# A change to a kernel

A Trainium2 kernel in raw Bass. Each change is traced through the code before it is run; then its result is given, and at the end why.

## The inputs

From the reference program:

~~~python
D_MODEL = 1024
BATCH = 1
SEQ = 512
DEPTH = 1
SB_HEADS = 8
SB_HEAD_DIM = 64
SB_WIDTH = SB_HEADS * SB_HEAD_DIM
SB_BLOCK = 128
GLA_HEADS = 4
GLA_DK = 64
GLA_DV = 128
GLA_KW = GLA_HEADS * GLA_DK
GLA_VW = GLA_HEADS * GLA_DV
GLA_RANK = 16
GLA_TAU = 16.0
GLA_CHUNK = 64
D_FF = 2816
CONV_WIDTH = 3
EPS = 1e-6
IN_SIZES = (SB_WIDTH, SB_WIDTH, SB_WIDTH,
            GLA_KW, GLA_KW, GLA_VW, GLA_VW,
            GLA_RANK,
            D_MODEL, D_MODEL)
IN_TOTAL = sum(IN_SIZES)
DEPTH_2 = 2
GRID_W = 64
POOL_WINDOWS = (2, 4, 8, 16)
N_POOL_GROUPS = 4
POOL_GROUP_DIM = D_MODEL // 8
POOL_DIM = N_POOL_GROUPS * POOL_GROUP_DIM
ATT_HEADS = 8
ATT_KV_HEADS = 2
ATT_HEAD_DIM = D_MODEL // 16
ATT_Q_DIM = ATT_HEADS * ATT_HEAD_DIM
ATT_KV_DIM = ATT_KV_HEADS * ATT_HEAD_DIM
Q_BLOCK = 128
ROPE_THETA = 10000.0
EVEN_IN_DIM = POOL_DIM + ATT_Q_DIM + 2 * ATT_KV_DIM
EVEN_MIX_DIM = POOL_DIM + ATT_Q_DIM
MLSTM_HEADS = 8
MLSTM_QK_DIM = D_MODEL // 16
N_GATES = 4 * MLSTM_HEADS
def setup_inputs(seed=0):
    out = dict(first_inputs(seed))
    for name, value in second_inputs(seed + 1).items():
        if name != "x":
            out[name + "_2"] = value
    return out
def setup_inputs(seed=0):
    import zlib
    import numpy as np
    out = dict(_drawn_inputs(seed))
    spreads = {}
    factors = {'norm_mix_g': 2.862,
     'b_gate': 8.0,
     'b_alpha': 3.321,
     'gla_norm_g': 7.572,
     'norm_ffn_g': 3.556,
     'conv_b': 8.0,
     'ev_b_pool_2': 5.955,
     'ev_q_gain_2': 8.0,
     'ev_k_gain_2': 8.0,
     'od_conv_b_2': 24.249}
    for name, (base, spread) in spreads.items():
        noise = np.random.default_rng([zlib.crc32(name.encode()), seed]).standard_normal(out[name].shape)
        drawn = base * np.exp(spread * noise) if base else spread * noise
        out[name] = __import__('jax').numpy.asarray(drawn.astype(out[name].dtype))
    for name, factor in factors.items():
        out[name] = (out[name] * factor).astype(out[name].dtype)
    return out
~~~

## The kernel

This version passes the check below. Parts that the changes do not touch are left out, as marked.

~~~python
from contextlib import ExitStack
import math
import numpy as np
import concourse.bass as bass
from concourse import mybir
F = mybir.dt.float32
R = mybir.dt.float32r
ALU = mybir.AluOpType
ACT = mybir.ActivationFunctionType
AX_X = mybir.AxisListType.X
P = 128
T = 512
TB = T // P
D = 1024
KT = D // P
FF = 2816
HALF = FF // P // 2
# ... lines 18 to 26 left out
for _name, _w in (("norm_mix", KT), ("b_gate", 16), ("b_alpha", 2), ("gla_g", 4), ("norm_ffn", KT),
                  ("conv_w", 3 * 22), ("conv_b", 22), ("norm_final", KT), ("c", KT), ("ada_b", 96),
# ... lines 29 to 44 left out
WIDTH = {"F": 2048, "T": 2048, "KV": 2048, "S": 1024, "B": 1024, "D": HALF * P}
STAGES = [("sb_q", "F", 2), ("sb_k", "F", 2), ("sb_v", "T", 2),
          ("g_q", "F", 1), ("g_k", "F", 1),
          ("g_v", "T", 2), ("g_r", "F", 2), ("g_a", "S", 1), ("gates", "F", 8), ("branch", "B", 8),
          ("out", "F", 4), ("up0", "F", HALF), ("down0", "D", KT), ("up1", "F", HALF), ("down1", "D", KT),
          ("pool_u", "F", 2), ("att_q", "F", 2), ("att_kv", "KV", 1), ("att_out", "F", 4),
          ("e_up0", "F", HALF), ("e_down0", "D", KT), ("e_up1", "F", HALF), ("e_down1", "D", KT),
          ("ml_qk", "F", 4), ("ml_v", "T", 4), ("ml_g", "S", 1), ("ml_o", "F", 4), ("ml_out", "F", 4),
          ("o_up0", "F", HALF), ("o_down0", "D", KT), ("o_up1", "F", HALF), ("o_down1", "D", KT)]
C0, KIND, COUNT = {}, {}, {}
_c = 0
for _name, _k, _cnt in STAGES:
    C0[_name], KIND[_name], COUNT[_name] = _c, _k, _cnt
# ... lines 58 to 64 left out
def end_of(stage):
    return C0[stage] + COUNT[stage]
def build(nc, xT, w2048, w1024, w1408, ada, par_d, cst_d, gla_d, rope_d, pool_d, outT):
    with ExitStack() as ctx:
        def sb(name, shape, dt=F):
# ... lines 70 to 72 left out
        h = sb("h", [P, KT, T])
        xh, xl = sb("xh", [P, KT, T], R), sb("xl", [P, KT, T], R)
        raw = sb("raw", [P, 2, 2048])
        wh, wl = sb("wh", [P, 2, 2048], R), sb("wl", [P, 2, 2048], R)
        zh, zl = sb("zh", [P, HALF, T], R), sb("zl", [P, HALF, T], R)
        par, cst = sb("par", [P, PAR_W]), sb("cst", [P, CST_W])
        mod = sb("mod", [P, 2, 48])
        cond = sb("cond", [P, KT])
        small = sb("small", [P, 256])
        arena = sb("arena", [P, 28, T])
        pairs = ctx.enter_context(nc.psum_tensor("pairs", [P, 4, T], F))
        aux = ctx.enter_context(nc.psum_tensor("aux", [P, 4, T], F))
# ... lines 85 to 91 left out
        hi_done, lo_done = sem("hi_done"), sem("lo_done")
# ... lines 93 to 97 left out
        def chunk_loop(eng, stage, body, lo=0, hi=None):
            c0 = C0[stage]
            c, end = c0 + lo, c0 + (COUNT[stage] if hi is None else hi)
            while c < end and c < 2:
                body(c, c % 2, c - c0)
                c += 1
            pairs_n = (end - c) // 2
            if pairs_n > 1:
                with eng.Fori(0, pairs_n) as i:
                    body(i * 2 + c, c % 2, i * 2 + (c - c0))
                    body(i * 2 + (c + 1), (c + 1) % 2, i * 2 + (c + 1 - c0))
            elif pairs_n == 1:
                body(c, c % 2, c - c0)
                body(c + 1, (c + 1) % 2, c + 1 - c0)
            c += 2 * pairs_n
            if c < end:
                body(c, c % 2, c - c0)
        def is_static(c):
            return isinstance(c, int)
# ... lines 117 to 150 left out
        def square(a, name, g, tiles, slot):
            if not (is_static(g) and g < 2):
# ... lines 153 to 160 left out
        def square_add(v, name, g, slot):
            w = SQ_GROUPS[name][1]
            v.wait_ge(sq_done, g + 1)
            if not (is_static(g) and g < 1):
                v.wait_ge(sq_acc, g)
            v.tensor_tensor(SQ_ACC[:, 0:w, :], SQ_ACC[:, 0:w, :], SQ[slot][:, 0:w, :], ALU.add).then_inc(sq_acc, 1)
        def norm_act(a, name):
# ... lines 168 to 174 left out
            elif name == "n_e1":
                for k in range(KT):
# ... lines 177 to 185 left out
            _, shift = norm_cols(name)
            m = n if n < 2 else n - 1
            for k in range(KT):
                a.wait_ge(xn_done, KT * m + k + 1)
                if shift is None:
                    a.activation(xh[:, k, :], XN[:, k % 2, :], ACT.Copy).then_inc(xh_done, 1)
                else:
                    a.activation(xh[:, k, :], XN[:, k % 2, :], ACT.Identity, bias=shift(k)).then_inc(xh_done, 1)
        def norm_pe(p, name):
            n = NORM_OF[name]
            groups, w = SQ_GROUPS[name]
            if n:
                p.wait_ge(rstd_done, n)
            p.wait_ge(consts, 32)
            p.wait_ge(sq_acc, SQ_BASE[name] + groups)
            for i in range(w):
                mm = p.matmul(aux[:, 0, :], cm("ones"), SQ_ACC[:, i, :], start=(i == 0), stop=(i == w - 1))
            mm.then_inc(sq_sum, 1)
        def norm_dve(v, name):
            n = NORM_OF[name]
            scale, shift = norm_cols(name)
            if name == "n_mix":
                square_zero(v, name)
                for i in range(4):
                    square_add(v, name, i, i % 2)
            v.wait_ge(rstd_done, n + 1)
            if name == "n_final":
                square_zero(v, "n_e1")
                for k in range(KT + 1):
                    if k < KT:
                        v.scalar_tensor_tensor(h[:, k, :], h[:, k, :], scale(k), RSTD, ALU.mult, ALU.mult
                                               ).then_inc(h_final, 1)
                    if k:
                        square_add(v, "n_e1", SQ_BASE["n_e1"] + k - 1, (k - 1) % 2)
                return
            m = n if n < 2 else n - 1
            for k in range(KT + 1):
                if k < KT:
                    if k >= 2:
                        v.wait_ge(x_ready, KT * m + k - 1)
                    v.scalar_tensor_tensor(XN[:, k % 2, :], h[:, k, :], scale(k), RSTD, ALU.mult, ALU.mult
                                           ).then_inc(xn_done, 1)
                if k:
                    v.wait_ge(xh_done, KT * m + k)
                    src, dst = XN[:, (k - 1) % 2, :], xl[:, k - 1, :]
                    hi = xh[:, k - 1, :].bitcast(F)
                    if shift is None:
                        v.tensor_tensor(dst, src, hi, ALU.subtract).then_inc(x_ready, 1)
                    else:
                        v.scalar_tensor_tensor(dst, src, shift(k - 1), hi, ALU.add, ALU.subtract
                                               ).then_inc(x_ready, 1)
        def hi_part(a, c, slot):
            a.wait_ge(raw_full[slot], c * 8 + (16 if slot == 0 else 8))
# ... lines 239 to 244 stand in the diff
                p.wait_ge(*ready)
            passes = ((wh, 0), (wl, 0), (wh, 1))
            def first(c, slot, l):
                p.wait_ge(lo_done, c + 1)
                if not (is_static(c) and c < 2):
                    p.wait_ge(drained, c - 1)
                for k in range(KT):
                    p.wait_ge(x_ready, KT * norm + k + 1)
                    for m in range(2):
                        for w, part in passes:
                            at = k * 256 + m * P
                            mm = p.matmul(pairs[:, 2 * slot + m, :], w[:, slot, at:at + P], (xh, xl)[part][:, k, :],
                                          start=(k == 0 and w is wh and part == 0), stop=(k == KT - 1 and part == 1))
                mm.then_inc(mm_done, 1)
                ada_step_pe(c, slot, l)
            def ada_step_pe(c, slot, l):
                if stage in ADA_OF:
                    ada_pe(p, l + (ADA_OF[stage] - 1), 1 - ada_slot(stage, slot), 0 if ADA_OF[stage] < ADA_N else 1)
            def body(c, slot, l):
                p.wait_ge(lo_done, c + 1)
                if not (is_static(c) and c < 2):
                    p.wait_ge(drained, c - 1)
                src = (zh, zl) if stage in ("att_out", "ml_out") else (xh, xl)
                if kind in ("F", "KV"):
                    for m in range(2 if kind == "F" else 1):
                        for k in range(KT):
                            for w, part in passes:
                                at = k * 256 + m * P
                                mm = p.matmul(pairs[:, 2 * slot + m, :], w[:, slot, at:at + P], src[part][:, k, :],
                                              start=(k == 0 and w is wh and part == 0),
                                              stop=(k == KT - 1 and part == 1))
                if kind in ("T", "KV"):
                    n = 256 if kind == "T" else P
                    for tb in range(TB):
                        if kind == "T":
                            dst = pairs[:, 2 * slot + tb // 2, (tb % 2) * 256:(tb % 2) * 256 + 256]
                        else:
                            dst = pairs[:, 2 * slot + 1, tb * P:(tb + 1) * P]
                        for k in range(KT):
                            for w, part in passes:
                                at = k * 256 + (0 if kind == "T" else P)
                                mm = p.matmul(dst, src[part][:, k, tb * P:(tb + 1) * P], w[:, slot, at:at + n],
                                              start=(k == 0 and w is wh and part == 0),
                                              stop=(k == KT - 1 and part == 1))
                if kind in ("S", "B", "D"):
                    src = (xh, xl) if kind == "S" else (zh, zl)
                    tiles = {"S": [range(KT)], "B": [range(4), range(4, 8)], "D": [range(HALF)]}[kind]
                    for m, ks in enumerate(tiles):
                        for k in ks:
                            for w, part in passes:
                                mm = p.matmul(pairs[:, 2 * slot + m, :], w[:, slot, k * P:(k + 1) * P],
                                              src[part][:, k, :],
                                              start=(k == ks[0] and w is wh and part == 0),
                                              stop=(k == ks[-1] and part == 1))
                mm.then_inc(mm_done, 1)
                ada_step_pe(c, slot, l)
            if norm is None:
                chunk_loop(p, stage, body)
            else:
                chunk_loop(p, stage, first, hi=1)
                chunk_loop(p, stage, body, lo=1)
        def hi_only(a, stage):
            last = 1 if end_of(stage) == N_CHUNKS else 0
            norm = NORM_OF_STAGE.get(stage)
            def body(c, slot, l):
                hi_part(a, c + 1, 1 - slot)
                if norm:
                    w = SQ_GROUPS[norm][1]
                    a.wait_ge(drained, c + 1)
                    square(a, norm, l + SQ_BASE[norm], h[:, bass.ds(l * w, w), :], slot)
            chunk_loop(a, stage, body, hi=COUNT[stage] - last)
        def drain_copy(v, stage, dst, scale=1.0):
            def body(c, slot, l):
                v.wait_ge(mm_done, c + 1)
                src = pairs[:, 2 * slot:2 * slot + 2, :]
                if KIND[stage] == "T":
                    src = src.rearrange("p b (t n) -> p (b t) n", n=256)
                v.tensor_scalar(dst(l), src, scale, None, ALU.mult).then_inc(drained, 1)
# ... lines 323 to 328 stand in the diff
                    if gate is None:
                        v.tensor_tensor(tile, pairs[:, 2 * slot:2 * slot + 1, :], tile, ALU.add).then_inc(drained, 1)
                    else:
                        v.scalar_tensor_tensor(tile, pairs[:, 2 * slot:2 * slot + 1, :], gate(l), tile,
                                               ALU.mult, ALU.add).then_inc(drained, 1)
                elif gate is None:
                    tile = h[:, bass.ds(l * 2, 2), :]
                    v.tensor_tensor(tile, pairs[:, 2 * slot:2 * slot + 2, :], tile, ALU.add).then_inc(drained, 1)
                else:
                    for m in range(2):
                        tile = h[:, bass.ds(l * 2 + m, 1), :]
                        ins = v.scalar_tensor_tensor(tile, pairs[:, 2 * slot + m:2 * slot + m + 1, :],
                                                     gate(l * 2 + m), tile, ALU.mult, ALU.add)
                    ins.then_inc(drained, 1)
            norm = NORM_OF_STAGE.get(stage)
            def body_add(c, slot, l):
                body(c, slot, l)
                square_add(v, norm, l + (SQ_BASE[norm] - 1), 1 - slot)
            if norm:
                square_zero(v, norm)
                chunk_loop(v, stage, body, hi=1)
# ... lines 350 to 355 stand in the diff
        a_copied, conv_done, act_done = s("a_copied"), s("conv_done"), s("act_done")
        hid_done, hid_hi, conv_step = s("hid_done"), s("hid_hi"), s("conv_step")
        APAD = arena[:, 0:4, :].rearrange("p a b -> p (a b)")
        apad = [APAD[:, i * 1024:i * 1024 + T + 2] for i in range(2)]
        CONV = arena[:, 4:6, :]
        ACTV = arena[:, 6:8, :]
        HID = arena[:, 8:10, :]
        def up_act(a, stage):
            first = stage in ("up0", "up1")
            n0 = UP_N[stage] * HALF
            def last(c, slot, l):
                body(c, slot, l, ahead=False)
            def body(c, slot, l, ahead=True):
                a.wait_ge(mm_done, c + 1)
                f = l + n0
                if first:
                    a.activation(apad[slot][:, 2:T + 2], pairs[:, 2 * slot, :], ACT.Copy).then_inc(a_copied, 1)
                    if ahead:
                        hi_part(a, c + 2, slot)
                    a.wait_ge(conv_done, f + 1)
                    a.activation(ACTV[:, slot, :], CONV[:, slot, :], ACT.Gelu_apprx_tanh).then_inc(act_done, 1)
                else:
                    a.activation(ACTV[:, slot, :], pairs[:, 2 * slot, :], ACT.Silu).then_inc(act_done, 1)
                    if ahead:
                        hi_part(a, c + 2, slot)
                a.wait_ge(hid_done, f + 1)
                a.wait_ge(consts, 32)
                a.activation(zh[:, bass.ds(l, 1), :], HID[:, slot:slot + 1, :], ACT.Copy).then_inc(hid_hi, 1)
            hi_part(a, C0[stage] + 1, (C0[stage] + 1) % 2)
            chunk_loop(a, stage, body, hi=COUNT[stage] - 1)
            chunk_loop(a, stage, last, lo=COUNT[stage] - 1)
        def up_dve(v, stage):
# ... lines 388 to 393 stand in the diff
                    ada_dve(v, l + ADA_OF[stage], ada_slot(stage, slot))
                if first:
                    v.wait_ge(a_copied, f + 1)
                    w = lambda tap: pc_at("conv_w", l + (tap * 22 + half))
                    v.tensor_scalar(CONV[:, slot, :], apad[slot][:, 0:T], w(0), pc_at("conv_b", l + half),
                                    ALU.mult, ALU.add).then_inc(conv_step, 1)
                    v.wait_ge(conv_step, f * 2 + 1)
                    v.scalar_tensor_tensor(CONV[:, slot, :], apad[slot][:, 1:T + 1], w(1), CONV[:, slot, :],
                                           ALU.mult, ALU.add).then_inc(conv_step, 1)
                    v.wait_ge(conv_step, f * 2 + 2)
                    v.scalar_tensor_tensor(CONV[:, slot, :], apad[slot][:, 2:T + 2], w(2), CONV[:, slot, :],
                                           ALU.mult, ALU.add).then_inc(conv_done, 1)
                v.wait_ge(act_done, f + 1)
                v.tensor_tensor(HID[:, slot, :], ACTV[:, slot, :], pairs[:, 2 * slot + 1, :], ALU.mult
                                ).then_inc(hid_done, 1)
# ... lines 409 to 415 stand in the diff
        ada_acc = sb("ada_acc", [P, 2, 256])
        ADA_OF = {"up0": 2, "up1": 2 + HALF, "e_up0": ADA_N + 2, "e_up1": ADA_N + 2 + HALF}
        def ada_load(sp, A, slot):
            if not (is_static(A) and A < 2):
                sp.wait_ge(ada_acc_done, A - 1)
            sp.dma_start(ada_raw[:, slot, :], ada[bass.ds(A, 1), :, :].rearrange("a p n -> p (a n)")
                         ).then_inc(ada_full[slot], 16)
        def ada_dve(v, A, slot):
            v.wait_ge(ada_full[slot], A * 8 + (16 if slot == 0 else 8))
            if not (is_static(A) and A < 2):
                v.wait_ge(ada_sum, A - 1)
            acc = ada_acc[:, slot, :]
            v.tensor_scalar(acc, ada_raw[:, slot, 0:256], cond[:, 0:1], None, ALU.mult).then_inc(ada_step, 1)
            for k in range(1, KT):
                v.wait_ge(ada_step, A * (KT - 1) + k)
                v.scalar_tensor_tensor(acc, ada_raw[:, slot, k * 256:(k + 1) * 256], cond[:, k:k + 1], acc,
                                       ALU.mult, ALU.add).then_inc(ada_step if k < KT - 1 else ada_acc_done, 1)
        def ada_pe(p, A, slot, layer):
            p.wait_ge(ada_acc_done, A + 1)
            for m in range(2):
                mm = p.matmul(aux[:, 1, bass.ds((A - layer * ADA_N) * 2 + m, 1)], ada_acc[:, slot, m * P:(m + 1) * P],
                              cm("ones")[:, 0:1], start=True, stop=True)
            mm.then_inc(ada_sum, 1)
        def ada_slot(stage, slot):
            return (slot + C0[stage] + ADA_OF[stage]) % 2
        mod_done = sem("mod_done")
        def mod_dve(v, layer):
            v.wait_ge(ada_sum, ADA_N * (layer + 1))
            v.tensor_tensor(mod[:, layer, :], aux[:, 1, 0:48], pc("ada_b", 48 * layer, 48), ALU.add
                            ).then_inc(mod_done, 1)
            v.wait_ge(mod_done, 2 * layer + 1)
            two = mod[:, layer, :].rearrange("p (a b) -> p a b", a=2)[:, :, 8:16]
            v.tensor_scalar(two, two, 1.0, None, ALU.add).then_inc(mod_done, 1)
        SBQ, SBK = arena[:, 0:4, :], arena[:, 4:8, :]
        SBV = arena[:, 8:12, :]
        SB_EL = arena[:, 12:14, :]
        SB_W = arena[:, 14:16, :]
        SB_SPA = arena[:, 16:19, :].rearrange("p a b -> p (a b)")
        sp_at = [0, 512, 896, 1152]
        SB_SP = [SB_SPA[:, sp_at[i]:sp_at[i] + T - P * i] for i in range(TB)]
        b_qk, b_cap, b_exp, b_ln = sem("b_qk"), sem("b_cap"), sem("b_exp"), sem("b_ln")
        b_max, b_sp, b_tri, b_w, b_pv = sem("b_max"), sem("b_sp"), sem("b_tri"), sem("b_w"), sem("b_pv")
        z_hi, z_lo = sem("z_hi"), sem("z_lo")
        SB_N = SB_H * TB
        def sb_pe(p):
            p.wait_ge(drained, end_of("sb_v"))
            def qk(n):
                hd, i = n // TB, TB - 1 - n % TB
                r = (hd % 2) * SB_D
                if n >= 3:
                    p.wait_ge(b_w, n - 2)
                p.matmul(aux[:, n % 3, 0:T - P * i], SBK[r:r + SB_D, hd // 2, i * P:(i + 1) * P],
                         SBQ[r:r + SB_D, hd // 2, i * P:T], start=True, stop=True).then_inc(b_qk, 1)
# ... lines 469 to 520 left out
        def sb_dve(v):
            def out_lo(pr):
                v.wait_ge(z_hi, pr + 1)
                v.tensor_tensor(zl[:, pr, :], aux[:, 3, :], zh[:, pr, :].bitcast(F), ALU.subtract).then_inc(z_lo, 1)
            for n in range(SB_N):
# ... lines 526 to 533 left out
                elif n:
# ... lines 535 to 646 left out
        def gla_dve(v):
            v.wait_ge(g_pre, 2)
            v.wait_ge(gla_in, 16)
            for j in range(2):
                v.tensor_scalar(G_NX[:, j, :], aux[:, j, :], -1.0, pc("b_alpha", j), ALU.mult, ALU.subtract
# ... lines 652 to 662 left out
            v.tensor_tensor(G_EE.rearrange("p j (n c) -> p (j n) c", c=GLA_C),
                            cum[:, :, GLA_C - 1:GLA_C].to_broadcast([P, 2 * GN, GLA_C]), cum, ALU.subtract
# ... lines 665 to 695 left out
            for hd in range(GLA_H):
# ... lines 697 to 705 left out
                v.tensor_tensor(zl[:, 4 + hd, :], t, zh[:, 4 + hd, :].bitcast(F), ALU.subtract).then_inc(z_lo, 1)
# ... lines 707 to 711 left out
        def gates_dve(v):
            def body(c, slot, l):
                v.wait_ge(mm_done, c + 1)
                for m in range(2):
                    ins = v.tensor_scalar(GATE[:, bass.ds(l * 2 + m, 1), :], pairs[:, 2 * slot + m:2 * slot + m + 1, :],
                                          pc_at("b_gate", l * 2 + m), None, ALU.add)
                ins.then_inc(drained, 1)
            chunk_loop(v, "gates", body)
        def gates_act(a):
            def body(c, slot, l):
                hi_part(a, c + 1, 1 - slot)
                a.wait_ge(drained, c + 1)
                a.wait_ge(consts, 32)
                tile = GATE[:, bass.ds(l * 2, 2), :]
                a.activation(tile, tile, ACT.Sigmoid).then_inc(gate_done, 1)
            chunk_loop(a, "gates", body)
        def branch_dve(v):
            v.wait_ge(gate_done, COUNT["gates"])
            def body(c, slot, l):
                v.wait_ge(mm_done, c + 1)
                for b in range(2):
                    v.tensor_tensor(BT[:, 2 * slot + b:2 * slot + b + 1, :], GATE[:, bass.ds(l + 8 * b, 1), :],
                                    pairs[:, 2 * slot + b:2 * slot + b + 1, :], ALU.mult).then_inc(br_t, 1)
                v.wait_ge(br_t, l * 2 + 2)
                v.tensor_tensor(BY[:, slot, :], BT[:, 2 * slot, :], BT[:, 2 * slot + 1, :], ALU.add).then_inc(br_y, 1)
                v.wait_ge(br_hi, l + 1)
                v.tensor_tensor(xl[:, bass.ds(l, 1), :], BY[:, slot:slot + 1, :], xh[:, bass.ds(l, 1), :].bitcast(F),
                                ALU.subtract).then_inc(drained, 1)
            chunk_loop(v, "branch", body)
        def branch_act(a):
            def body(c, slot, l):
                hi_part(a, c + 1, 1 - slot)
                a.wait_ge(br_y, l + 1)
                a.wait_ge(consts, 32)
                a.activation(xh[:, bass.ds(l, 1), :], BY[:, slot:slot + 1, :], ACT.Copy).then_inc(br_hi, 1)
            chunk_loop(a, "branch", body)
# ... lines 748 to 764 left out
        def pool_dve(v):
# ... lines 766 to 769 left out
            for g in range(4):
# ... lines 771 to 789 left out
                v.tensor_tensor(own, PW[(g + 1) % 2][:, 0:T], own, ALU.subtract).then_inc(u_pooled, 1)
# ... lines 791 to 795 left out
        def pool_out_dve(v):
            for g in range(5):
# ... lines 798 to 801 left out
                if g:
                    v.wait_ge(z_hi, 8 + g)
                    v.tensor_tensor(zl[:, g - 1, :], UP[:, g - 1, PAD:PAD + T], zh[:, g - 1, :].bitcast(F),
                                    ALU.subtract).then_inc(z_lo, 1)
# ... lines 806 to 896 left out
        def att_dve(v):
# ... lines 898 to 921 left out
            def out_lo(pr):
                v.wait_ge(z_hi, 12 + pr + 1)
                v.tensor_tensor(zl[:, 4 + pr, :], aux[:, 3, :], zh[:, 4 + pr, :].bitcast(F), ALU.subtract
# ... lines 925 to 944 left out
        def conv5_dve(v):
# ... lines 946 to 950 left out
            def body(c, slot, l):
                v.wait_ge(mm_done, c + 1)
                v.wait_ge(m_conv, l * 10)
                pads = arena[:, 16 + 4 * slot:20 + 4 * slot, :].rearrange("p (m a) b -> p m (a b)", m=2)
                v.tensor_scalar(pads[:, :, 2:T + 2], pairs[:, 2 * slot:2 * slot + 2, :], 1.0, None, ALU.mult
                                ).then_inc(drained, 1)
                v.wait_ge(drained, c + 1)
                for m in range(2):
                    pad = pads[:, m, :]
                    at = l * 2 + m
                    dst = CO[:, 2 * slot + m, :]
                    w = lambda tap: pc_at("od_conv_w", at + tap * 8)
                    v.tensor_scalar(dst, pad[:, 0:T], w(0), pc_at("od_conv_b", at), ALU.mult, ALU.add
                                    ).then_inc(m_conv, 1)
                    for tap in range(1, 5):
                        v.wait_ge(m_conv, l * 10 + (5 * m + tap))
                        out = dst if tap < 4 else MQK[:, bass.ds(at, 1), :]
                        src0, src1 = pad[:, tap:tap + T], dst
                        if tap == 4:
                            src0 = pads[:, m:m + 1, tap:tap + T]
                            src1 = CO[:, 2 * slot + m:2 * slot + m + 1, :]
                        v.scalar_tensor_tensor(out, src0, w(tap), src1, ALU.mult, ALU.add).then_inc(m_conv, 1)
            chunk_loop(v, "ml_qk", body)
# ... lines 974 to 980 left out
        def gate_rows_dve(v):
            def body(c, slot, l):
                v.wait_ge(mm_done, c + 1)
                b = pairs[:, 2 * slot, :]
                v.tensor_scalar(rows["gi"][0:GROW, :], b[0:GROW, :], pc("gate_b", 0)[0:GROW], None, ALU.add
                                ).then_inc(m_gate, 1)
                v.tensor_scalar(rows["gf"][0:GROW, :], b[64:64 + GROW, :], pc("gate_b", 1)[64:64 + GROW], -1.0,
                                ALU.add, ALU.mult).then_inc(drained, 1)
            chunk_loop(v, "ml_g", body)
        def scans_dve(v):
# ... lines 991 to 1013 left out
            v.tensor_tensor(r40("m"), r40("mx"), r40("sum"), ALU.subtract).then_inc(m_m, 1)
# ... lines 1015 to 1050 left out
        def ml_pe(p):
# ... lines 1052 to 1072 left out
            for hd in range(ML_H + 1):
                for i in range(TB):
                    if hd < ML_H:
                        for d in range(2):
                            (lo, hi), _, _ = span(d, i)
# ... lines 1078 to 1081 left out
                            e = ME[:, 2 * d + i % 2, lo:hi]
                            p.matmul(pairs[:, d, lo:hi], MV[:, i, hd * P:(hd + 1) * P], e, start=(i == 0),
                                     stop=(i == TB - 1), skip_group_check=True)
                            p.matmul(pairs[:, 2 + d, lo:hi], cm("ones"), e, start=(i == 0), stop=(i == TB - 1),
# ... lines 1086 to 1102 left out
        def ml_act(a):
# ... lines 1104 to 1111 left out
            for hd in range(ML_H + 1):
                for i in range(TB):
                    for d in range(2 if hd < ML_H else 0):
                        _, (dlo, dhi), (lo, hi) = span(d, i)
# ... lines 1116 to 1121 left out
                        if hi > lo:
                            a.activation(e[:, lo:hi], M_MX[d][:, lo:hi], ACT.Exp,
# ... lines 1124 to 1157 left out
        def ml_dve(v):
            for hd in range(ML_H + 1):
                for i in range(TB):
                    for d in range(2 if hd < ML_H else 0):
                        (lo, hi), (dlo, dhi), _ = span(d, i)
# ... lines 1163 to 1170 left out
                    for d in range(2 if hd < ML_H else 0):
                        (lo, hi), _, _ = span(d, i)
                        v.wait_ge(k_e, 8 * hd + 2 * i + d + 1)
                        v.wait_ge(k_z, TB * hd + i + 1)
                        e = ME[:, 2 * d + i % 2, lo:hi]
                        v.scalar_tensor_tensor(e, aux[:, i % 2, lo:hi], SB_D ** -0.5, e, ALU.mult, ALU.mult
# ... lines 1177 to 1195 left out
        def ml_o_act(a):
            def body(c, slot, l):
                hi_part(a, c + 1, 1 - slot)
                a.wait_ge(mm_done, c + 1)
                a.activation(OSIG[:, 2 * slot:2 * slot + 2, :], pairs[:, 2 * slot:2 * slot + 2, :], ACT.Sigmoid
                             ).then_inc(o_sig, 1)
                a.wait_ge(o_val, l + 1)
                a.wait_ge(consts, 32)
                a.activation(zh[:, bass.ds(l * 2, 2), :], OV[:, 2 * slot:2 * slot + 2, :], ACT.Copy).then_inc(z_hi, 1)
            chunk_loop(a, "ml_o", body)
        def ml_o_dve(v):
            def body(c, slot, l):
                v.wait_ge(o_sig, l + 1)
                for m in range(2):
                    ins = v.tensor_tensor(OV[:, 2 * slot + m:2 * slot + m + 1, :], MQK[:, bass.ds(l + 4 * m, 1), :],
                                          OSIG[:, 2 * slot + m:2 * slot + m + 1, :], ALU.mult)
                ins.then_inc(o_val, 1)
                v.wait_ge(z_hi, l + (16 + 1))
                v.tensor_tensor(zl[:, bass.ds(l * 2, 2), :], OV[:, 2 * slot:2 * slot + 2, :],
                                zh[:, bass.ds(l * 2, 2), :].bitcast(F), ALU.subtract).then_inc(drained, 1)
            chunk_loop(v, "ml_o", body)
        block = ctx.enter_context(nc.Block())
        streams = {2048: w2048, 1024: w1024, HALF * P: w1408}
        def gate_col(layer, base):
            return lambda i: mod[:, layer, bass.ds(i + base, 1)]
        @block.sync
        def _(sp):
            sp.dma_start(par[:, :], par_d).then_inc(consts, 16)
            sp.dma_start(cst[:, :], cst_d).then_inc(consts, 16)
            for i in range(4):
                sp.dma_start(h[:, 2 * i:2 * i + 2, :], xT[:, 2 * i * T:(2 * i + 2) * T]
                             .rearrange("p (k t) -> p k t", t=T)).then_inc(x_in[i], 16)
            for stage, kind, _ in STAGES:
                w = WIDTH[kind]
                if stage == "g_q":
                    sp.wait_ge(drained, end_of("sb_q"))
                    sp.dma_start(G_CST[:, 0:GLA_W], gla_d).then_inc(gla_in, 16)
                def body(c, slot, l):
                    if not (is_static(c) and c < 2):
                        sp.wait_ge(lo_done, c - 1)
                    sp.dma_start(raw[:, slot, 0:w], streams[w][bass.ds(l + ROW0[stage], 1), :, :]
                                 .rearrange("a p n -> p (a n)")).then_inc(raw_full[slot], 16)
                    if stage in ADA_OF:
                        ada_load(sp, l + ADA_OF[stage], ada_slot(stage, slot))
                if stage not in ("out", "att_out"):
                    chunk_loop(sp, stage, body)
                else:
                    chunk_loop(sp, stage, body, hi=2)
                    layer = 0 if stage == "out" else 1
                    if layer == 0:
                        sp.wait_ge(drained, end_of("branch"))
                    else:
                        sp.wait_ge(z_lo, 16)
                    for A in (ADA_N * layer, ADA_N * layer + 1):
                        ada_load(sp, A, A % 2)
                    chunk_loop(sp, stage, body, lo=2)
            for k in range(KT):
                sp.wait_ge(drained, C0["o_down1"] + k + 1)
                sp.dma_start(outT[:, k * T:(k + 1) * T], h[:, k, :]).then_inc(stored, 16)
            sp.wait_ge(stored, 16 * KT)
        @block.gpsimd
        def _(g):
# ... lines 1258 to 1267 stand in the diff
            a.activation(cond[:, :], pc("c", 0, KT), ACT.Silu).then_inc(s("cond_done"), 1)
            norm_act(a, "n_mix")
            for stage in ("sb_q", "sb_k", "sb_v"):
                hi_only(a, stage)
            sb_act(a)
            for stage in ("g_q", "g_k", "g_v", "g_r", "g_a"):
                hi_only(a, stage)
            gla_act(a)
            gates_act(a)
            branch_act(a)
            hi_only(a, "out")
            norm_act(a, "n_ffn")
            for i in range(2):
                up_act(a, f"up{i}")
                hi_only(a, f"down{i}")
            a.wait_ge(drained, end_of("up1"))
            a.dma_start(ROPE[:, :, :], rope_d.rearrange("p (a t) -> p a t", t=T)).then_inc(rope_in, 16)
            a.dma_start(POOLC[:, :, :], pool_d.rearrange("p (a t) -> p a t", t=T)).then_inc(pool_in, 16)
            norm_act(a, "n_final")
            norm_act(a, "n_e1")
            for stage in ("pool_u", "att_q", "att_kv"):
                hi_only(a, stage)
            pool_out_act(a)
            att_act(a)
            hi_only(a, "att_out")
            norm_act(a, "n_e2")
            for i in range(2):
                up_act(a, f"e_up{i}")
                hi_only(a, f"e_down{i}")
            norm_act(a, "n_o1")
            hi_only(a, "ml_qk")
            a.wait_ge(m_conv, 40)
            a.activation(MQK, MQK, ACT.Silu).then_inc(m_silu, 1)
            for stage in ("ml_v", "ml_g"):
                hi_only(a, stage)
            a.preload_act_table_set("natural_log_exp_and_others")
            scans_act(a)
            ml_act(a)
            ml_o_act(a)
            hi_only(a, "ml_out")
            norm_act(a, "n_o2")
            for i in range(2):
                up_act(a, f"o_up{i}")
                hi_only(a, f"o_down{i}")
        @block.vector
        def _(v):
            norm_dve(v, "n_mix")
            drain_copy(v, "sb_q", lambda l: SBQ[:, bass.ds(l * 2, 2), :], SB_D ** -0.5)
            drain_copy(v, "sb_k", lambda l: SBK[:, bass.ds(l * 2, 2), :])
            drain_copy(v, "sb_v", lambda l: SBV[:, :, bass.ds(l * 256, 256)])
            sb_dve(v)
            drain_copy(v, "g_q", lambda l: GQ, SB_D ** -0.5)
            drain_copy(v, "g_k", lambda l: GK)
# ... lines 1321 to 1325 left out
            chunk_loop(v, "g_a", low_rank)
# ... lines 1327 to 1346 left out
            v.wait_ge(x_ready, KT * 3)
# ... lines 1348 to 1358 left out
            chunk_loop(v, "att_kv", kv)
# ... lines 1360 to 1456 left out
def pool_reciprocals():
    t = np.arange(T)
    rows = []
    for w in (2, 4, 8, 16):
        lo, hi = np.clip(t - w // 2, 0, T), np.clip(t + w - w // 2, 0, T)
        rows.append(np.float32(1.0) / (hi - lo).astype(np.float32))
    return np.broadcast_to(np.concatenate(rows)[None], (P, 4 * T)).astype(np.float32)
def lay_out(i):
# ... lines 1465 to 1479 left out
    half = HALF * P
# ... lines 1481 to 1519 left out
    arrays = {
        "xT": np.ascontiguousarray(i["x"][0].T.reshape(KT, P, T).transpose(1, 0, 2)).reshape(P, KT * T),
        "w2048": np.concatenate(streams[2048]), "w1024": np.concatenate(streams[1024]),
        "w1408": np.concatenate(streams[HALF * P]),
# ... lines 1524 to 1528 left out
def kernel(**inputs):
# ... lines 1530 to 1533 left out
    aps = [nc.dram_tensor(n, a.shape, F, kind="ExternalInput").ap() for n, a in arrays.items()]
    out = nc.dram_tensor("outT", (P, KT * T), F, kind="ExternalOutput").ap()
# ... lines 1536 to 1538 left out
    return np.ascontiguousarray(got.reshape(P, KT, T).transpose(2, 1, 0)).reshape(1, T, D)
~~~

## The check

Each version is built for the chip and then run in the instruction-level simulator with its race detector on. The run must end, and the outputs must be finite and agree with the reference within bounds. A version can fail by a data race, a semaphore race, a deadlock, NaN or inf, wrong values, a read of memory that it has not written, or a refusal by the build. The simulator fills memory that was never written with NaN and refuses most reads of bytes that still belong to an earlier tile.

## Change 1, to the kernel above

~~~diff
--- before.py
+++ after.py
@@ -239,6 +239,11 @@
             if not (is_static(c) and c < 2):
                 a.wait_ge(mm_done, c - 1)
             a.activation(wh[:, slot, :], raw[:, slot, :], ACT.Copy).then_inc(hi_done, 1)
+        def lo_part(eng, c, slot, w):
+            eng.wait_ge(hi_done, c + 1)
+            eng.tensor_tensor(wl[:, slot, 0:w], raw[:, slot, 0:w], wh[:, slot, 0:w].bitcast(F), ALU.subtract
+                              ).then_inc(lo_done, 1)
+        LO_DVE = ("o_up0", "o_down0", "o_up1", "o_down1")
         def linear_pe(p, stage, ready=None, norm=None):
             kind = KIND[stage]
             if ready:
@@ -323,6 +328,8 @@
             chunk_loop(v, stage, body)
         def drain_residual(v, stage, gate=None):
             def body(c, slot, l):
+                if stage == "o_down0" or (stage == "o_down1" and not (is_static(l) and l == KT - 1)):
+                    lo_part(v, c + 1, 1 - slot, 2048)
                 v.wait_ge(mm_done, c + 1)
                 if KIND[stage] == "D":
                     tile = h[:, bass.ds(l, 1), :]
@@ -350,6 +357,9 @@
                 chunk_loop(v, stage, body_add, lo=1)
                 last = COUNT[stage] - 1
                 square_add(v, norm, SQ_BASE[norm] + last, (C0[stage] + last) % 2)
+            elif stage == "o_down1":
+                chunk_loop(v, stage, body, hi=KT - 1)
+                chunk_loop(v, stage, body, lo=KT - 1)
             else:
                 chunk_loop(v, stage, body)
         UP_N = {"up0": 0, "up1": 1, "e_up0": 2, "e_up1": 3, "o_up0": 4, "o_up1": 5}
@@ -388,6 +398,9 @@
             first = stage in ("up0", "up1")
             n0 = UP_N[stage] * HALF
             half = HALF if stage in ("up1",) else 0
+            def body_lo(c, slot, l):
+                body(c, slot, l)
+                lo_part(v, c + 2, slot, 2048)
             def body(c, slot, l):
                 f = l + n0
                 if stage in ADA_OF:
@@ -409,7 +422,13 @@
                 v.wait_ge(hid_hi, f + 1)
                 v.tensor_tensor(zl[:, bass.ds(l, 1), :], HID[:, slot:slot + 1, :],
                                 zh[:, bass.ds(l, 1), :].bitcast(F), ALU.subtract).then_inc(drained, 1)
-            chunk_loop(v, stage, body)
+            if stage in LO_DVE:
+                v.wait_ge(lo_done, C0[stage] + 1)
+                lo_part(v, C0[stage] + 1, (C0[stage] + 1) % 2, 2048)
+                chunk_loop(v, stage, body_lo, hi=HALF - 1)
+                chunk_loop(v, stage, body, lo=HALF - 1)
+            else:
+                chunk_loop(v, stage, body)
         ada_full = [sem("ada_full0"), sem("ada_full1")]
         ada_step, ada_acc_done, ada_sum = sem("ada_step"), sem("ada_acc_done"), sem("ada_sum")
         ada_raw = arena[:, 10:18, :].rearrange("p (s x) b -> p s (x b)", s=2)
@@ -1258,10 +1277,11 @@
             for stage, kind, _ in STAGES:
                 w = WIDTH[kind]
                 def body(c, slot, l):
-                    g.wait_ge(hi_done, c + 1)
-                    g.tensor_tensor(wl[:, slot, 0:w], raw[:, slot, 0:w], wh[:, slot, 0:w].bitcast(F), ALU.subtract
-                                    ).then_inc(lo_done, 1)
-                chunk_loop(g, stage, body)
+                    lo_part(g, c, slot, w)
+                if stage not in LO_DVE:
+                    chunk_loop(g, stage, body)
+                elif stage == "o_up0":
+                    chunk_loop(g, stage, body, hi=1)
         @block.scalar
         def _(a):
             a.wait_ge(consts, 32)
~~~

### Trace

**Step 1. The hunks.**
- Hunk 1 adds `lo_part(eng, c, slot, w)`, which waits on `hi_done`, reads `raw` and `wh`, writes `wl` and increments `lo_done`. It also adds the tuple `LO_DVE`.
- Hunk 2 puts `lo_part(v, c + 1, 1 - slot, 2048)` at the head of the `drain_residual` body for `o_down0`, and for `o_down1` except where `l` is a static 7.
- Hunk 3 splits the `o_down1` loop into l 0..6 and l 7.
- Hunk 4 adds `body_lo`, which is `body` followed by `lo_part(v, c + 2, slot, 2048)`.
- Hunk 5 makes `up_dve` wait on `lo_done`, run `lo_part` for the stage's second chunk, loop `body_lo` for l 0..9 and run `body` for l 10.
- Hunk 6 makes gpsimd use `lo_part`, skip the `LO_DVE` stages and keep only the first chunk of `o_up0`.

**Step 2. Chunk numbers.** HALF is 2816/128/2 = 11. Summing `STAGES`: ml_out is 131..134, o_up0 135..145, o_down0 146..153, o_up1 154..164, o_down1 165..172, and the total is 173.

**Step 3. Is every chunk's low part made once and in order?** gpsimd ends with c = 135, since `chunk_loop(g, stage, body, hi=1)` runs one static trip. On the vector engine, o_up0 does 136, then `body_lo` for c = 135..144 does 137..146. o_down0 has c = 146..153 and does 147..154. o_up1 does 155, then c = 154..163 gives 156..165. o_down1 has c = 165..171 and does 166..172. That is 136..172 with neither gap nor repeat.

**Step 4. The `o_down1` split.** With `hi=KT - 1`, seven chunks give three Fori pairs (165..170) and a static trip c = 171, l = 6. A dynamic `l` fails `is_static`, so the `not (...)` is true and `lo_part` runs. l = 6 also runs it, for chunk 172. The second call gives c = 172, slot 0, l = 7 and skips it. No wait on `hi_done` 174 is issued, a value that would never come, because `hi_only` stops at `COUNT[stage] - last`.

**Step 5. Slots.** Inside Fori the slot is `c % 2` of a Python integer. c + 2 has the slot of c, and c + 1 has `1 - slot`. For o_up0, `(C0[stage] + 1) % 2` is 136 % 2 = 0. Each agrees with the slot that `hi_part` gets on ScalarE: `hi_part(a, c + 2, slot)` and `hi_part(a, c + 1, 1 - slot)`.

**Step 6. Can two incrementing engines confuse a wait on `lo_done`?** gpsimd's last increment brings it to 136. Before its first `lo_part`, the vector engine has `v.wait_ge(lo_done, C0[stage] + 1)`, that is 136. All of gpsimd's increments therefore precede the vector engine's first, and value 137 has one possible maker. At o_up1 the same wait asks for 155, which the vector engine's own chunk 154 has supplied. The semaphore stays unambiguous.

**Step 7. Does the start of o_up0 lock?** ScalarE makes `hi_part(135)` in `hi_only(a, "ml_out")` at c = 134, then runs `norm_act(a, "n_o2")`, then `hi_part(136)`, which needs `mm_done` 135, meaning chunk 134. gpsimd's 135 needs `hi_done` 136. The load of 136 needs `lo_done` 135. `norm_act` needs `xn_done` from the vector engine's norm. The vector engine's call order there is in left-out lines; the norm has to precede `up_dve`, as chunk 135 needs `x_ready`. Nothing points back to the vector engine's wait, so it ends.

**Step 8. A middle trip of o_up0, c = 139, slot 1.** PE needs `lo_done` 140, made after body 137, and `drained` 138, made by body 137. ScalarE sees `mm_done` 140, increments `act_done`, then runs `hi_part(141)`, which needs the load of 141 (that load waits `lo_done` 140) and `mm_done` 140. Both are met. The vector engine waits `act_done`, increments `hid_done`, waits `hid_hi`, writes `zl`, then takes `lo_part(141)` on `hi_done` 142, which ScalarE incremented before `hid_hi`. PE meanwhile can start 140, whose low part came after body 138. At the last trip, c = 145, neither side looks ahead.

**Step 9. Placing `lo_part` before the drain in the down stages.** Take c = 146. `lo_part(147)` needs `hi_done` 148. ScalarE's `hi_part(147)` needs `mm_done` 146, chunk 145, long complete. At c = 150, `hi_part(151)` needs `mm_done` 150, chunk 149. That chunk needs `lo_done` 150 (made in body 148) and `drained` 148 (end of body 147). All come from earlier vector work, so the wait ahead of `mm_done` 151 cannot close a cycle. If a norm were attached to a stage, `hi_only` would wait `drained` only after its `hi_part`.

**Step 10. The seam 153 to 155.** Body 153 makes 154 after `hi_part(154)`, which `hi_only` issues at c = 153. Then `lo_part(155)` needs `hi_part(155)` from the head of `up_act`: `mm_done` 154, chunk 153, whose low part body 152 made. The load of 155 waits `lo_done` 154, chunk 153, also made. At 165, ScalarE's `hi_part` at c = 163 and `body_lo` at c = 163 match.

**Step 11. Is `wl` overwritten while PE reads it?** For chunk c, `hi_part` waits `mm_done` c - 1, so chunk c - 2 in that slot is finished, and `lo_part` waits `hi_done` c + 1. The first vector writes into gpsimd's slots (136 over 134, 137 over 135) follow the same chain. PE's `p.wait_ge(lo_done, c + 1)` orders its read. `raw` is reloaded only after `lo_done` c - 1, so both readers of chunk c - 2 are finished.

**Step 12. Width 2048 on D chunks.** A D load fills columns 0:1408 of `raw`. Columns 1408:2048 hold what an earlier F load (2048 wide) wrote to that slot, so they are finite and written. `hi_part` writes all of `wh[:, slot, :]`. The extra `wl` columns are not read by the D matmuls, which stop at k = 10, and F chunk 154 rewrites the whole width. The load of 154 into slot 0 waits `lo_done` 153, which covers chunk 152's wide read.

**Step 13. Operands.** The instruction has two SBUF inputs from partition 0, so the cross-quadrant hang on the Trainium skill's VectorE page does not arise. Its output is float32r in SBUF, as in the vector engine's `xl` and `zl` subtracts. The difference is the same fp32 subtraction. The neighbours in the queue touch `h`, `zl`, `HID` and PSUM, none shared with `wl` or `raw`, so no same-engine read-after-write appears.

**Step 14. Names.** `body_lo` is defined above `body` but called only after both exist. `lo_part` and `LO_DVE` sit in `build` above every use, and gpsimd's `w` is read while its stage is current.

**Step 15. Weighing.** No fault was met. The riskiest access is the vector engine's write of `wl` for chunk 136 and after, on a semaphore that gpsimd also increments. `v.wait_ge(lo_done, C0[stage] + 1)` orders the hand-over, and `eng.wait_ge(hi_done, c + 1)` behind `a.wait_ge(mm_done, c - 1)` protects the bytes. Left-out lines hold the vector engine's late call order, a small residue of doubt. The forecast is a pass.

Verdict before the run: it passes the check (chance of passing: 90 in 100).

### Result

The version passed the check. It also gave the right result on a Trainium2 chip.

## Why change 1 passed

A near version failed with a semaphore race:

~~~text
SemaphoreRace: DVE (I-6401) increments semaphore 103:lo_done from 136 to 137 and is not ordered after SP (I-11801)'s wait for it >= 136, which can be met by Pool (I-1066) (incremented it to 136) and also by this update: on hardware the wait may pass after either.
~~~

From that version to this one:

~~~diff
--- before.py
+++ after.py
@@ -424,4 +424,5 @@
                                 zh[:, bass.ds(l, 1), :].bitcast(F), ALU.subtract).then_inc(drained, 1)
             if stage in LO_DVE:
+                v.wait_ge(lo_done, C0[stage] + 1)
                 lo_part(v, C0[stage] + 1, (C0[stage] + 1) % 2, 2048)
                 chunk_loop(v, stage, body_lo, hi=HALF - 1)
~~~

`lo_done` is one counter with two producers. Pool's last kept chunk is 135, by `chunk_loop(g, stage, body, hi=1)` for `o_up0`, and raises it from 135 to 136. The vector engine makes chunk 136 onwards.

In `lo_part`, `eng.wait_ge(hi_done, c + 1)` orders the vector engine after ScalarE's high part. `hi_done` 137 does not show that Pool finished chunk 135. Without another wait, the vector engine could supply count 136 first.

The added `v.wait_ge(lo_done, C0[stage] + 1)` is `>= 136` here. Only Pool can meet it, so the vector engine's first increment is 136 to 137.

The near version lacks exactly that line, and its message names the pair: Pool's I-1066 to 136 and the vector engine's I-6401 from 136 to 137, against SP's wait for `>= 136`. That wait is likely the one before loading chunk 137, from `sp.wait_ge(lo_done, c - 1)`. Passed early, it would let the load overwrite the `raw` slot that Pool still reads for chunk 135 (not run).

The deciding rule behind the message: an increment that a `>=` wait did not count but that could help to meet it must be ordered after the wait or after the increments that the wait counted. The given chip result covers the passing version; no chip run of the near version is shown.

The trace in hindsight. Step 6 decided it: it asked whether two engines can confuse a wait on `lo_done` and closed it with the line whose absence the near run reports. Step 11's claim that `raw` is reloaded only after its readers rests on that hand-over. The recount agrees: 173 chunks, `o_up0` from 135 to 145, Pool ending at count 136, the vector engine taking chunks 136 to 172.



Step 7 rested on left-out lines for the vector engine's call order, and step 9 left the norm mapping conditional. The pass settles that this build neither deadlocked nor raced, and that the 2048-wide subtraction on D chunks read no unwritten memory.

To carry over. When the increments of one counting semaphore move from one engine to another partway, check that the new engine's first increment is ordered after the old engine's last one, as a wait for its final count makes it, or after every wait that it could otherwise help to meet. A wait on the shared input's semaphore does not by itself give that order, as `hi_done` 137 does not here.
